# A change to a kernel

A Trainium2 kernel in Tile. Each change is traced through the code before it is run; then its result is given, and at the end why.

## The inputs

From the reference program:

~~~python
D_MODEL = 1024
BATCH = 1
SEQ = 512
DEPTH = 1
CTX_LEN = 256
GRID_W = 64
CONV_W = 1024
CONV_K = 31
LRU_W = 1024
LRU_HEADS = 16
LRU_HD = LRU_W // LRU_HEADS
LRU_CONV_K = 4
LRU_PAD = ((LRU_CONV_K - 1) // 2, LRU_CONV_K // 2)
LRU_C = 8.0
FFN_W = 2560
FFN_K = 3
N_MOD = 6
EPS = 1e-6
IN_W = 2 * CONV_W + 2 * LRU_W + 2 * D_MODEL
SPLIT_IN = (2 * CONV_W, 2 * CONV_W + LRU_W, 2 * CONV_W + 2 * LRU_W)
kernel_name = 'hybrid_conformer_rglru_prefix_dit'
_drawn_inputs = setup_inputs
def setup_inputs(seed: int = 0) -> dict:
    key = jax.random.key(seed)
    ks = jax.random.split(key, 32)
    def nrm(k, shape, scale):
        return jax.random.normal(k, shape, jnp.float32) * scale
    def gain(k, shape):
        return 1.0 + 0.05 * jax.random.normal(k, shape, jnp.float32)
    u = jax.random.uniform(ks[21], (DEPTH, 2, LRU_W), jnp.float32, minval=0.9, maxval=0.999)
    a = u ** (1.0 / LRU_C)
    lam = jnp.log(a) - jnp.log1p(-a)
    return {
        'x': nrm(ks[0], (BATCH, SEQ, D_MODEL), 1.0),
        'c': nrm(ks[1], (BATCH, D_MODEL), 1.0),
        'ctx': nrm(ks[2], (BATCH, CTX_LEN, D_MODEL), 1.0),
        'c_ctx': nrm(ks[3], (D_MODEL,), 1.0),
        'w_ada': nrm(ks[4], (DEPTH, D_MODEL, N_MOD * D_MODEL), 0.5 * D_MODEL ** -0.5),
        'b_ada': nrm(ks[5], (DEPTH, N_MOD * D_MODEL), 0.02),
        'g_pre_mix': gain(ks[6], (DEPTH, D_MODEL)),
        'g_post_mix': gain(ks[7], (DEPTH, D_MODEL)),
        'g_pre_ffn': gain(ks[8], (DEPTH, D_MODEL)),
        'g_post_ffn': gain(ks[9], (DEPTH, D_MODEL)),
        'w_in': nrm(ks[10], (DEPTH, D_MODEL, IN_W), D_MODEL ** -0.5),
        'dw_conv': nrm(ks[11], (DEPTH, CONV_K, CONV_W), CONV_K ** -0.5),
        'ln_conv_g': gain(ks[12], (DEPTH, CONV_W)),
        'ln_conv_b': nrm(ks[13], (DEPTH, CONV_W), 0.02),
        'w_proj_conv': nrm(ks[14], (DEPTH, CONV_W, D_MODEL), CONV_W ** -0.5),
        'lru_conv_w': nrm(ks[15], (DEPTH, LRU_CONV_K, LRU_W), LRU_CONV_K ** -0.5),
        'lru_conv_b': nrm(ks[16], (DEPTH, LRU_W), 0.02),
        'w_rgate': nrm(ks[17], (DEPTH, 2, LRU_HEADS, LRU_HD, LRU_HD), LRU_HD ** -0.5),
        'b_rgate': nrm(ks[18], (DEPTH, 2, LRU_W), 0.02),
        'w_igate': nrm(ks[19], (DEPTH, 2, LRU_HEADS, LRU_HD, LRU_HD), LRU_HD ** -0.5),
        'b_igate': nrm(ks[20], (DEPTH, 2, LRU_W), 0.02),
        'lru_lambda': lam,
        'w_proj_lru': nrm(ks[22], (DEPTH, LRU_W, D_MODEL), LRU_W ** -0.5),
        'w_out': nrm(ks[23], (DEPTH, D_MODEL, D_MODEL), D_MODEL ** -0.5),
        'w_up': nrm(ks[24], (DEPTH, D_MODEL, 2 * FFN_W), D_MODEL ** -0.5),
        'dw_ffn': nrm(ks[25], (DEPTH, FFN_K, FFN_K, 2 * FFN_W), 1.0 / FFN_K),
        'w_down': nrm(ks[26], (DEPTH, FFN_W, D_MODEL), FFN_W ** -0.5),
    }
def setup_inputs(seed=0):
    import zlib
    import numpy as np
    out = dict(_drawn_inputs(seed))
    spreads = {}
    factors = {'g_pre_mix': 3.248,
     'g_post_mix': 3.648,
     'g_pre_ffn': 2.975,
     'g_post_ffn': 3.782,
     'ln_conv_g': 24.687,
     'ln_conv_b': 59.267,
     'lru_conv_b': 2.753,
     'b_rgate': 26.615,
     'b_igate': 23.385}
    for name, (base, spread) in spreads.items():
        noise = np.random.default_rng([zlib.crc32(name.encode()), seed]).standard_normal(out[name].shape)
        drawn = base * np.exp(spread * noise) if base else spread * noise
        out[name] = __import__('jax').numpy.asarray(drawn.astype(out[name].dtype))
    for name, factor in factors.items():
        out[name] = (out[name] * factor).astype(out[name].dtype)
    return out
~~~

## The kernel

This version passes the check below. Parts that the changes do not touch are left out, as marked.

~~~python
from contextlib import ExitStack
import concourse.bass as bass
import concourse.tile as tile
from concourse import mybir
from concourse._compat import with_exitstack
from concourse.masks import make_identity
F32 = mybir.dt.float32
F32R = mybir.dt.float32r
AF = mybir.ActivationFunctionType
ALU = mybir.AluOpType
PSUM = bass.MemoryType.PSUM
D = 1024
NB = 8
T = 512
TC = 256
TA = T + TC
FW = 20
GW = 64
GH = T // GW
EPS = 1e-6
_COLS = [("b_ada", 48), ("g_pre_mix", 8), ("g_post_mix", 8), ("g_pre_ffn", 8), ("g_post_ffn", 8),
         ("ln_g", 8), ("ln_b", 8), ("lru_b", 8), ("b_r", 16), ("b_i", 16), ("lam", 16), ("c", 8), ("c_ctx", 8),
         ("lru_w", 32), ("dw31", 248), ("dw9", 360)]
_OFF = {}
# ... lines 25 to 28 left out
NP = _n
@with_exitstack
def backbone_kernel(es: ExitStack, tc: tile.TileContext, x, ctxt, par, wadq, wada, win, wgate, wpc, wpl, wout,
                    wup, wdn, out):
    nc = tc.nc
    V, S, G, PE = nc.vector, nc.scalar, nc.gpsimd, nc.tensor
    es.enter_context(tc.manual_schedule())
    const = es.enter_context(tc.tile_pool(name="const", bufs=1))
    ring = es.enter_context(tc.tile_pool(name="ring", bufs=1))
    tmp = es.enter_context(tc.tile_pool(name="tmp", bufs=4))
    st = es.enter_context(tc.tile_pool(name="st", bufs=4))
    pa = es.enter_context(tc.tile_pool(name="pa", bufs=1))
    pd = es.enter_context(tc.tile_pool(name="pd", bufs=1))
    es_g = ExitStack()
    pg = es_g.enter_context(tc.tile_pool(name="pg", bufs=1))
    ps_cv = es.enter_context(tc.tile_pool(name="ps_cv", bufs=2, space=PSUM))
    ps_mm = es.enter_context(tc.tile_pool(name="ps_mm", bufs=2, space=PSUM))
    P = const.tile([128, NP], F32, name="P")
    nc.sync.dma_start(out=P, in_=par)
    def col(name, i=0, n=None):
        o, w = _OFF[name]
        return P[:, o + i:o + (w if n is None else i + n)]
    idn = const.tile([128, 128], F32, name="idn")
    make_identity(nc, idn)
    ones = const.tile([128, 128], F32, name="ones")
    G.memset(ones, 1.0)
    mones = const.tile([128, 128], F32, name="mones")
    G.memset(mones, 1.0 / D)
    def flat(t):
        return t.rearrange("p a b -> p (a b)") if len(t.shape) == 3 else t
    def mm2(name):
        return ps_mm.tile([128, 1024], F32, tag="mm2", name=name)
    def mm1(name):
        return ps_mm.tile([128, 512], F32, tag="mm1", name=name)
    turn = [0]
    def mm_any(name):
        turn[0] += 1
        return mm1(name) if turn[0] % 2 else mm2(name)[:, 0:512]
    def cv_tile(name):
        return ps_cv.tile([128, 512], F32, tag="cv", name=name)
    def t_tile(name):
        return tmp.tile([128, 512], F32, tag="t", name=name)
    seq, index, raws, ready, pos = [], {}, {}, {}, {"dma": 0, "cvt": 0}
    def queue(key, src, shape, dst=None, raw=False):
        index[key] = len(seq)
        seq.append((src, shape, dst, raw))
    def dma_to(i):
        while pos["dma"] < min(len(seq), i + 1):
            n = pos["dma"]
            src, shape, _, _ = seq[n]
            if n < 5:
                raws[n] = pq.tile([128] + shape, F32, tag="wa", bufs=10, name="raw")
            else:
                raws[n] = ring.tile([128] + shape, F32, tag="raw", bufs=3, name="raw")
            nc.sync.dma_start(out=raws[n], in_=src)
            pos["dma"] += 1
    def cvt_to(i):
        while pos["cvt"] < min(len(seq), i + 1):
            n = pos["cvt"]
            dma_to(n)
            _, shape, dst, raw = seq[n]
            if raw:
                ready[n] = raws.pop(n)
            else:
                if dst is None:
                    hl = (ring.tile([128] + shape, F32R, tag="whi", bufs=4, name="whi"),
                          ring.tile([128] + shape, F32R, tag="wlo", bufs=4, name="wlo"))
                else:
                    hl = dst()
                t = raws.pop(n)
                S.activation(out=flat(hl[0]), in_=flat(t), func=AF.Copy)
                G.tensor_sub(flat(hl[1]), flat(t), flat(hl[0]))
                ready[n] = hl
            pos["cvt"] += 1
    def W(key, look=2, ahead=2):
        i = index[key]
        cvt_to(i + look)
        dma_to(i + look + ahead)
        return ready[i]
    def mm3(o, lh, ll, rh, rl, first, last):
        PE.matmul(o, lh, rh, start=first, stop=False)
        PE.matmul(o, lh, rl, start=False, stop=False)
        PE.matmul(o, ll, rh, start=False, stop=last)
    def split(src, hi, lo, eng=None):
        S.activation(out=hi, in_=src, func=AF.Copy)
        (eng or V).tensor_sub(lo, src, hi)
    def block(ps, w, rh, rl, ks=range(NB)):
        hi, lo = w
        for k in ks:
            mm3(ps, hi[:, k, :], lo[:, k, :], rh[:, k, :], rl[:, k, :], k == 0, k == NB - 1)
    def rstd_of(ss, name):
        sd = st.tile([128, 1], F32, tag="sd", name="sd" + name)
        S.activation(out=sd, in_=ss, func=AF.Sqrt, scale=1.0 / D, bias=EPS)
        r = st.tile([128, 1], F32, tag="rs", name="rs" + name)
        V.reciprocal(r, sd)
        return r
    es_r = ExitStack()
    ph = es_r.enter_context(tc.tile_pool(name="ph", bufs=1, side="right", reuse_waits="tile"))
    es_q = ExitStack()
    pq = es_q.enter_context(tc.tile_pool(name="pq", bufs=1, side="right", reuse_waits="tile"))
    xs = pg.tile([128, 4, D], F32, tag="g", name="xs")
    xnT = pd.tile([128, NB, T], F32, tag="d", name="xnT")
    Ahi = pa.tile([128, NB, T], F32R, name="Ahi")
    Alo = pa.tile([128, NB, T], F32R, name="Alo")
    chi = ph.tile([128, NB, TC], F32R, name="chi")
    clo = ph.tile([128, NB, TC], F32R, name="clo")
    xcT = pq.tile([128, NB, TC], F32, name="xcT")
    w0h = ph.tile([128, NB, 128], F32R, name="w0h")
    w0l = ph.tile([128, NB, 128], F32R, name="w0l")
    wb = [NB, 128]
    queue(("xr", 0), win[16], wb, lambda: (w0h, w0l))
    queue(("g", 0), win[8], wb)
    queue(("v", 0), win[0], wb)
    queue(("g", 1), win[9], wb)
    queue(("v", 1), win[1], wb)
    for b in range(1, NB):
        queue(("xr", b), win[16 + b], wb)
        queue(("gate", b - 1), wgate[b - 1], [4, 128])
        if b + 1 < NB:
            queue(("g", b + 1), win[9 + b], wb)
            queue(("v", b + 1), win[1 + b], wb)
    for b in range(NB):
        queue(("gt", b), win[24 + b], wb)
        if b == 1:
            queue(("gate", 7), wgate[7], [4, 128])
    for b in range(NB):
        queue(("gb", b), win[40 + b], wb)
        queue(("yb", b), wpl[b], wb)
    for b in range(NB):
        queue(("ga", b), win[32 + b], wb)
    for b in range(NB):
        queue(("ya", b), wpc[b], wb)
        queue(("wa", 3, b), wada[1, :, b, :], [D], raw=True)
        if 1 < b:
            queue(("wo", b - 2), wout[128 * b - 256:128 * b - 128, :], [D], lambda b=b: wo_dst(b - 2))
    for k in (6, 7):
        queue(("wo", k), wout[128 * k:128 * k + 128, :], [D], lambda k=k: wo_dst(k))
    for i in range(FW):
        for s in range(2):
            queue(("up", i, s), wup[i + FW * (1 - s)], wb, (lambda s=s: up_dst(s)) if i == 2 else None)
        if i == 3 or i >= 4 and i % 2 == 0:
            j = 0 if i == 3 else (i - 2) // 2
            queue(("dn", j), wdn[0, j], [2, 512])
    queue(("dn", 9), wdn[0, 9], [2, 512])
    def norm_a(src_rows, slot, junk):
        nc.sync.dma_start(out=slot, in_=src_rows)
        ss = st.tile([128, 1], F32, tag="ss", name="ss")
        S.activation(out=junk, in_=slot, func=AF.Square, accum_out=ss)
        r = rstd_of(ss, "x")
        V.tensor_scalar(out=slot, in0=slot, scalar1=r, scalar2=None, op0=ALU.mult)
    def norm_b(slot, dst):
        for h in range(2):
            ps = cv_tile("tp_ps")
            for k in range(4):
                PE.transpose(ps[:, 128 * k:128 * k + 128], slot[:, 512 * h + 128 * k:512 * h + 128 * k + 128], idn)
            V.tensor_copy(dst[:, 4 * h:4 * h + 4, :], ps.rearrange("p (k t) -> p k t", k=4))
    sT = const.tile([128, NB, 32], F32, name="sT")
    G.memset(sT, 0.0)
    for v, nm in ((0, "c"), (1, "c_ctx")):
        S.activation(out=sT[:, :, v:v + 1], in_=col(nm).unsqueeze(2), func=AF.Silu)
    xrp = []
    for i in range(2):
        t = ph.tile([128, 773], F32, name=f"xrp{i}")
        G.memset(t, 0.0)
        xrp.append(t)
    for t in range(5):
        if t < 4:
            norm_a(x[128 * t:128 * t + 128, :], xs[:, t, :], flat(Alo[:, 2 * t:2 * t + 2, :]))
        if t:
            norm_b(xs[:, t - 1, :], xnT[:, :, 128 * t - 128:128 * t])
    adl = const.tile([128, 48], F32, name="adl")
    adc = const.tile([128, 16], F32, name="adc")
    gsl = const.tile([128, 8], F32, name="gsl")
    gsc = const.tile([128, 8], F32, name="gsc")
    wq = {}
    def ada_load(q):
        for k2 in range(4):
            wq[q, k2] = pq.tile([128, 2, 512], F32, tag="wa", bufs=10, name="wa")
            nc.sync.dma_start(out=wq[q, k2], in_=wadq[q, :, 2 * k2:2 * k2 + 2, :])
    adp = {}
    def ada_mm(q):
        adp[q] = big = cv_tile("ada_ps")
        acc = big[:, 0:128]
        for k2 in range(4):
            w = wq[q, k2]
            for k in range(2):
                for j in range(4):
                    PE.matmul(acc[32 * j:32 * j + 32, :], sT[:, 2 * k2 + k, :], w[:, k, 128 * j:128 * j + 128],
                              start=k2 == 0 and k == 0, stop=k2 == 3 and k == 1)
        adp[q] = big, t_tile("R")
        V.tensor_copy(adp[q][1][:, 0:128], acc)
    def ada_h(q):
        big, R = adp[q]
        tp = big[:, 128:256]
        PE.transpose(tp, R[:, 0:128], idn)
        tv = tp.rearrange("p (m j v) -> p m j v", m=2, j=2)
        for v, dst, gs in ((0, adl, gsl), (1, adc, gsc)):
            V.tensor_add(dst[:, 0:16].rearrange("p (m b) -> p m b", m=2)[:, :, 2 * q:2 * q + 2], tv[:, :, :, v],
                         col("b_ada", 0, 16).rearrange("p (m b) -> p m b", m=2)[:, :, 2 * q:2 * q + 2])
            V.scalar_tensor_tensor(out=gs[:, 2 * q:2 * q + 2], in0=dst[:, 8 + 2 * q:10 + 2 * q], scalar=1.0,
                                   in1=col("g_pre_mix", 2 * q, 2), op0=ALU.add, op1=ALU.mult)
            if v == 0:
                hs = []
                for k in (2 * q, 2 * q + 1):
                    h = t_tile("h")
                    V.tensor_scalar(out=h, in0=xnT[:, k, :], scalar1=gsl[:, k:k + 1], scalar2=adl[:, k:k + 1],
                                    op0=ALU.mult, op1=ALU.add)
                    hs.append(h)
                for k, h in zip((2 * q, 2 * q + 1), hs):
                    split(h, Ahi[:, k, :], Alo[:, k, :])
    def ada_step(k, w, acc):
        s = sT[:, k, 0:1]
        if k == 0:
            V.tensor_scalar(out=acc, in0=w, scalar1=s, scalar2=None, op0=ALU.mult)
        else:
            V.scalar_tensor_tensor(out=acc, in0=w, scalar=s, in1=acc, op0=ALU.mult, op1=ALU.add)
    def ada_cols(m, acc, big=None):
        big = cv_tile("ada_cp") if big is None else big
        for j in range(4):
            PE.matmul(big[32 * j:32 * j + 32, 0:256], ones[:, 0:32], acc[:, 256 * j:256 * j + 256], start=True, stop=True)
        R = t_tile("R2")
        V.tensor_copy(R[:, 0:256], big[:, 0:256])
        tp = big[:, 256:512]
        for q in range(2):
            PE.transpose(tp[:, 128 * q:128 * q + 128], R[:, 128 * q:128 * q + 128], idn)
        V.tensor_add(adl[:, 8 * m:8 * m + 8].rearrange("p (j q) -> p j q", q=2),
                     tp.rearrange("p (q j v) -> p j q v", q=2, j=4)[:, :, :, 0],
                     col("b_ada", 8 * m, 8).rearrange("p (j q) -> p j q", q=2))
    def ada_rows(m, gain, dst, big=None):
        cl = adl[:, 8 * m:8 * m + 8]
        V.tensor_mul(cl, cl, col(gain))
        for n in range(2):
            dg = t_tile("dg")
            for j in range(4):
                V.tensor_scalar(out=dg[:, 128 * j:128 * j + 128], in0=idn, scalar1=cl[:, 4 * n + j:4 * n + j + 1],
                                scalar2=None, op0=ALU.mult)
            ps = cv_tile("row_ps") if big is None else big
            PE.matmul(ps, ones, dg, start=True, stop=True)
            S.activation(out=dst[:, 512 * n:512 * n + 512], in_=ps, func=AF.Copy)
    glu = pg.tile([128, NB, T + 30], F32, tag="g", name="glu")
    G.memset(glu[:, :, 0:15], 0.0)
    G.memset(glu[:, :, T + 15:T + 30], 0.0)
    n_glu = [0]
    def gate_act(ps):
        t = t_tile("tg")
        S.activation(out=t, in_=ps, func=AF.Tanh, scale=0.5)
        return t
    def gate_mul(t, ps, dst):
        V.scalar_tensor_tensor(out=dst, in0=t, scalar=1.0, in1=ps, op0=ALU.add, op1=ALU.mult)
    def glu_mul(t, ps, b):
        gate_mul(t, ps, glu[:, b, 15:15 + T])
        n_glu[0] = b + 1
# ... lines 281 to 284 left out
    def firsts(bl, qs):
        for q in qs:
            for n in bl:
                key, ps = first[n]
                block(ps, ready[index[key]], Ahi, Alo, (2 * q, 2 * q + 1))
# ... lines 290 to 310 left out
    xc_tok = [pq.tile([128, D], F32, tag="wa", bufs=10, name="xc_tok") for _ in range(2)]
# ... lines 312 to 318 left out
    for k in range(0, NB, 2):
        h = t_tile("h").rearrange("p (a t) -> p a t", a=2)
        for a in range(2):
            V.tensor_scalar(out=h[:, a, :], in0=xcT[:, k + a, :], scalar1=gsc[:, k + a:k + a + 1],
                            scalar2=adc[:, k + a:k + a + 1], op0=ALU.mult, op1=ALU.add)
        split(h, chi[:, k:k + 2, :], clo[:, k:k + 2, :])
    wa = [pq.tile([128, D], F32, tag="wa", bufs=10, name="wa2") for _ in range(NB)]
    for k in range(NB):
        nc.sync.dma_start(out=wa[k], in_=wada[0, :, k, :])
    firsts((1, 2, 0, 3, 4), (3,))
    cvt_to(6)
    shalf = const.tile([128, 16], F32, name="shalf")
    nshalf = const.tile([128, 16], F32, name="nshalf")
    y = const.tile([128, 16], F32, name="y")
    lam, e, w, z2 = col("lam"), P[:, _OFF["c"][0]:_OFF["c"][0] + 16], nshalf, shalf
    S.activation(out=e, in_=lam, func=AF.Abs)
    S.activation(out=e, in_=e, func=AF.Exp, scale=-1.0)
    G.tensor_scalar(out=w, in0=e, scalar1=2.0, scalar2=None, op0=ALU.add)
    V.reciprocal(w, w)
    G.tensor_mul(w, w, e)
    G.tensor_mul(z2, w, w)
    terms = [1.0 / (2 * i + 1) for i in range(9)]
    G.tensor_scalar(out=y, in0=z2, scalar1=terms[8], scalar2=terms[7], op0=ALU.mult, op1=ALU.add)
    for i in range(6, -1, -1):
        G.tensor_mul(y, y, z2)
        G.tensor_scalar(out=y, in0=y, scalar1=terms[i], scalar2=None, op0=ALU.add)
    G.tensor_mul(y, y, w)
    G.tensor_scalar(out=e, in0=lam, scalar1=-0.5, scalar2=0.0, op0=ALU.mult, op1=ALU.max)
    G.tensor_add(y, y, e)
    G.tensor_scalar(out=shalf, in0=y, scalar1=8.0, scalar2=None, op0=ALU.mult)
    G.tensor_scalar(out=nshalf, in0=y, scalar1=-8.0, scalar2=None, op0=ALU.mult)
    hb = P[:, _OFF["b_r"][0]:_OFF["b_r"][0] + 32]
    V.tensor_scalar(out=hb, in0=hb, scalar1=0.5, scalar2=None, op0=ALU.mult)
    V.tensor_scalar(out=col("dw31"), in0=col("dw31"), scalar1=0.5, scalar2=None, op0=ALU.mult)
    tb, tcc = gate_act(psB[0]), gate_act(psC[:, 512:1024])
    block(psA[:, T:TA], ready[0], chi, clo)
    for k in range(3):
        ada_step(k, wa[k], wa[0])
    glu_mul(tb, psB[1], 0)
    glu_mul(tcc, psC[:, 0:512], 1)
    ps1 = mm2("xr_ps")
    block(ps1[:, 0:T], W(("xr", 1), 1, 2), Ahi, Alo)
    for k in range(3, NB):
        ada_step(k, wa[k], wa[0])
    ada_cols(2, wa[0])
    es_q.close()
    pl = es_r.enter_context(tc.tile_pool(name="pl", bufs=2, side="right", reuse_waits="tile"))
    lacc = [None]
    def conv31():
        for b0 in range(0, NB, 2):
            while n_glu[0] < b0 + 2:
                yield False
            cv = {}
            for b in (b0, b0 + 1):
                cv[b] = cv_tile("cv31")
                V.tensor_scalar(out=cv[b], in0=glu[:, b, 15:15 + T], scalar1=col("dw31", 31 * b + 15, 1), scalar2=None,
                                op0=ALU.mult)
                yield True
            for k in [i for i in range(1, 31) if i != 15] + [0]:
                for b in (b0, b0 + 1):
                    V.scalar_tensor_tensor(out=cv[b] if k else glu[:, b, 0:T], in0=glu[:, b, k:k + T],
                                           scalar=col("dw31", 31 * b + k, 1), in1=cv[b], op0=ALU.mult, op1=ALU.add)
                    yield True
            if b0 == 2:
                lacc[0] = st.tile([128, T], F32, tag="lnacc", bufs=1, name="lnsum")
                G.tensor_add(lacc[0], glu[:, 0, 0:T], glu[:, 1, 0:T])
            elif b0:
                ln_add(b0 - 2)
        ln_add(NB - 2)
    def ln_add(b0):
        for b in (b0, b0 + 1):
            G.tensor_add(lacc[0], lacc[0], glu[:, b, 0:T])
    rec = pd.tile([128, NB, T], F32, tag="d", name="rec")
    filler = conv31()
    def fill(n):
        for _ in range(n):
            if not next(filler, False):
                return
    xcs, lru = {}, {}
    def xr_post(b, ps):
        pad = xrp[b % 2]
        S.activation(out=pad[:, 1:1 + T], in_=ps[:, 0:T], func=AF.Copy)
        S.activation(out=pad[:, 515:515 + TC], in_=ps[:, T:TA], func=AF.Copy)
        lw = [col("lru_w", 4 * b + k, 1) for k in range(4)]
        xw = pl.tile([128, 770], F32, tag="xw", bufs=1, name="xw")
        S.activation(out=xw, in_=pad[:, 0:770], func=AF.Identity, scale=lw[0], bias=col("lru_b", b, 1))
        for k in (1, 2):
            V.scalar_tensor_tensor(out=xw, in0=pad[:, k:k + 770], scalar=lw[k], in1=xw, op0=ALU.mult, op1=ALU.add)
            fill(1)
        xc = pl.tile([128, TA], F32, tag="xc", name="xc")
        V.scalar_tensor_tensor(out=xc[:, 0:T], in0=pad[:, 3:3 + T], scalar=lw[3], in1=xw[:, 0:T],
                               op0=ALU.mult, op1=ALU.add)
        V.scalar_tensor_tensor(out=xc[:, T:TA], in0=pad[:, 517:517 + TC], scalar=lw[3], in1=xw[:, 514:770],
                               op0=ALU.mult, op1=ALU.add)
        xcs[b] = xc
    def xc_split(b):
        xh = pl.tile([128, TA], F32R, tag="xh", bufs=1, name="xh")
        xl = pl.tile([128, TA], F32R, tag="xl", bufs=1, name="xl")
        split(xcs[b], xh, xl, G)
        xcs[b] = (xcs[b], xh, xl)
    def gates(b, d):
        _, xh, xl = xcs[b]
        gh, gl = ready[index["gate", b]]
        for q in range(2):
            ps = mm2("gate_ps")
            for a0, a1 in ((0, T), (T, TA)):
                mm3(ps[:, a0:a1], gh[:, 2 * d + q, :], gl[:, 2 * d + q, :], xh[:, a0:a1], xl[:, a0:a1], True, True)
            lru[b, d, q] = ps
    def gates_act(b, d):
        i = 8 * d + b
        for q in range(2):
            t = pl.tile([128, TA], F32, tag=f"tg{q}", name=f"tg{q}")
            S.activation(out=t, in_=lru[b, d, q][:, 0:TA], func=AF.Tanh, scale=0.5, bias=hb[:, 16 * q + i:16 * q + i + 1])
            lru[b, d, q] = t
        tr, ti = lru[b, d, 0], lru[b, d, 1]
        a = pl.tile([128, TA], F32, tag="a", name="a")
        S.activation(out=a, in_=tr, func=AF.Exp, scale=nshalf[:, i:i + 1], bias=nshalf[:, i:i + 1])
        S.activation(out=tr, in_=tr, func=AF.Tanh, scale=shalf[:, i:i + 1], bias=shalf[:, i:i + 1])
        e2 = pl.tile([128, TA], F32, tag="e2", name="e2")
        G.tensor_mul(e2, a, a)
        lru[b, d] = (a, e2)
    def gates_dve(b, d):
        tr, ti = lru[b, d, 0], lru[b, d, 1]
        a, e2 = lru[b, d]
        V.scalar_tensor_tensor(out=ti, in0=ti, scalar=1.0, in1=xcs[b][0], op0=ALU.add, op1=ALU.mult)
        fill(1)
        V.scalar_tensor_tensor(out=e2, in0=e2, scalar=1.0, in1=tr, op0=ALU.add, op1=ALU.mult)
    def scans_act(b):
        for d in range(2):
            e2 = lru[b, d][1]
            S.activation(out=e2, in_=e2, func=AF.Sqrt, scale=0.25)
    def scans(b):
        u = []
        for d in range(2):
            (V, G)[d].tensor_mul(lru[b, d, 1], lru[b, d, 1], lru[b, d][1])
            u.append(lru[b, d, 1])
        av = [lru[b, d][0] for d in range(2)]
        hf, hb = lru[b, 0, 0], lru[b, 1, 0]
        V.tensor_tensor_scan(hf[:, T:TA], av[0][:, T:TA], u[0][:, T:TA], 0.0, ALU.mult, ALU.add)
        V.tensor_tensor_scan(rec[:, b, :], av[0][:, 0:T], u[0][:, 0:T], hf[:, TA - 1:TA], ALU.mult, ALU.add)
        V.tensor_tensor_scan(hb[:, TA - 1::-1], av[1][:, TA - 1::-1], u[1][:, TA - 1::-1], 0.0, ALU.mult, ALU.add)
        G.tensor_add(rec[:, b, :], rec[:, b, :], hb[:, 0:T])
    gts = {}
    def gt_block(b):
        gts[b] = mm2("gt_ps")[:, 0:512] if b in (4, 5) else mm1("gt_ps")
        block(gts[b], W(("gt", b)), Ahi, Alo)
    def gt_act(b):
        t = t_tile("ge")
        S.activation(out=t, in_=gts[b], func=AF.Gelu_apprx_tanh)
        gts[b] = t
    def gt_post(b):
        t = gts[b]
        V.tensor_mul(t, t, rec[:, b, :])
        split(t, rgh[:, b, :], rgl[:, b, :], G)
# ... lines 473 to 475 left out
    for b in range(1, NB):
        w = W(("xr", b))
        if b == 1:
            ps = ps1
        else:
            ps = mm2("xr_ps")
            block(ps[:, 0:T], w, Ahi, Alo)
        if b >= 2:
            scans_act(b - 2)
        block(ps[:, T:TA], w, chi, clo)
        if pend is not None:
            glu_mul(*pend)
            pend = None
        if b >= 2:
            scans(b - 2)
        fill(4)
        W(("gate", b - 1))
        if b == 1:
            psg = mm1("g_ps")
            block(psg, W(("g", 2)), Ahi, Alo)
        gates(b - 1, 0)
        xr_post(b, ps)
        gates_act(b - 1, 0)
        if b == 1:
            tg = gate_act(psg)
        elif b + 1 < NB:
            psg = mm1("g_ps")
            block(psg, W(("g", b + 1)), Ahi, Alo)
            tg = gate_act(psg)
        else:
            gt_block(0)
        gates(b - 1, 1)
        gates_dve(b - 1, 0)
        gates_act(b - 1, 1)
        xc_split(b)
        fill(2)
        if b + 1 < NB:
            psv = mm1("v_ps")
            block(psv, W(("v", b + 1)), Ahi, Alo)
            pend = (tg, psv, b + 1)
        else:
            gt_block(1)
        gates_dve(b - 1, 1)
        fill(4)
    W(("gate", 7), 2)
    scans_act(NB - 2)
    gt_act(0)
    gt_act(1)
    gates(7, 0)
    scans(NB - 2)
    gt_block(2)
    gates_act(7, 0)
    fill(2)
    gates(7, 1)
    gt_block(3)
# ... lines 531 to 541 left out
    pw1 = es_o.enter_context(tc.tile_pool(name="pw1", bufs=1, side="right", reuse_waits="tile"))
    es_s = ExitStack()
    prs = es_s.enter_context(tc.tile_pool(name="prs", bufs=1, side="right", reuse_waits="tile"))
    psa = es_s.enter_context(tc.tile_pool(name="psa", bufs=1, side="right", reuse_waits="tile"))
    rgh = prs.tile([128, NB, T], F32R, tag="h", name="rgh")
    rgl = prs.tile([128, NB, T], F32R, tag="l", name="rgl")
    for b in range(4):
        gt_post(b)
    for b in (6, 7):
        gt_block(b)
        gt_act(b - 2)
        gt_post(b - 2)
        fill(5)
    gt_act(6)
    gt_post(6)
    yb = None
    for b in range(NB):
        psg, ps = mm_any("gb_ps"), mm_any("yb_ps")
        block(psg, W(("gb", b)), Ahi, Alo)
        if b == 0:
            gt_act(NB - 1)
            gt_post(NB - 1)
            yb = pd.tile([128, NB, T], F32, tag="d", name="yb")
        fill(7)
        t = gate_act(psg)
        block(ps, W(("yb", b)), rgh, rgl)
        gate_mul(t, ps, yb[:, b, :])
        fill(7)
    gs2 = const.tile([128, 8], F32, name="gs2")
    ggb = pw1.tile([128, D], F32, name="ggb")
    ggb2 = const.tile([128, D], F32, name="ggb2")
    sa = psa.tile([128, NB, T], F32, name="sa")
    sq2 = [None, None]
    def ga_block(b):
        ps = mm_any("ga_ps")
        block(ps, W(("ga", b)), Ahi, Alo)
        S.activation(out=sa[:, b, :], in_=ps, func=AF.Tanh, scale=0.5)
    was = {}
    def ada_dma(k):
        n = k if k < 6 else k - 5
        was[k] = pw1.tile([128, D], F32, tag=f"wo{n // 2}{'hl'[n % 2]}", name="wa")
        nc.sync.dma_start(out=was[k], in_=wada[2, :, k, :])
    for b in range(3):
        ga_block(b)
        fill(7)
    fill(1000)
    cvt_to(index["ga", 5])
    for k in range(6):
        ada_dma(k)
    mean = cv_tile("mean")
    PE.matmul(mean, mones, lacc[0], start=True, stop=True)
    for b in range(NB):
        u = glu[:, b, 0:T]
        V.tensor_sub(u, u, mean)
        if b == 0:
            t = st.tile([128, T], F32, tag="lnacc", bufs=1, name="lnsq")
        else:
            t = ggb[:, 0:T] if b == 1 else t_tile("sq")
        S.activation(out=t, in_=u, func=AF.Square)
        if b < 2:
            sq2[b] = t
        elif b % 2:
            G.tensor_add(sq2[1], sq2[1], t)
        else:
            V.tensor_add(sq2[0], sq2[0], t)
    ga_block(3)
    ga_block(4)
    var = cv_tile("var")
    for i in range(2):
        PE.matmul(var, mones, sq2[i], start=i == 0, stop=i == 1)
    rl = st.tile([128, T], F32, tag="lnacc", bufs=1, name="lnrstd")
    S.activation(out=rl, in_=var, func=AF.Sqrt, bias=EPS)
    V.reciprocal(rl, rl)
    slh = prs.tile([128, NB, T], F32R, tag="h", name="slh")
    sll = prs.tile([128, NB, T], F32R, tag="l", name="sll")
    ga_block(5)
    for b in range(NB):
        u = glu[:, b, 0:T]
        V.tensor_mul(u, u, rl)
        S.activation(out=u, in_=u, func=AF.Silu, scale=col("ln_g", b, 1), bias=col("ln_b", b, 1))
        if b:
            u = glu[:, b - 1, 0:T]
            split(u, slh[:, b - 1, :], sll[:, b - 1, :])
        if b == 3:
            ga_block(6)
    u = glu[:, NB - 1, 0:T]
    split(u, slh[:, NB - 1, :], sll[:, NB - 1, :])
    ga_block(7)
    for k in range(NB):
        ada_step(k, was[k], was[0])
        if 0 < k < 3:
            ada_dma(k + 5)
    wog = pg.tile([128, 4, D], F32R, tag="g", name="wog")
    def wo_dst(k):
        if k < 3:
            return (pw1.tile([128, D], F32R, tag=f"wo{k}h", name=f"wo{k}h"),
                    pw1.tile([128, D], F32R, tag=f"wo{k}l", name=f"wo{k}l"))
        if k < 5:
            return wog[:, 2 * k - 6, :], wog[:, 2 * k - 5, :]
        if k < 6:
            return (ring.tile([128, D], F32R, tag="whi", bufs=4, name="whi"),
                    ring.tile([128, D], F32R, tag="wlo", bufs=4, name="wlo"))
        return pw2.tile([128, D], F32R, name=f"wo{k}h"), pw2.tile([128, D], F32R, name=f"wo{k}l")
    def up_dst(s):
        return (wog[:, 2 * s, :].rearrange("p (a b) -> p a b", a=NB),
                wog[:, 2 * s + 1, :].rearrange("p (a b) -> p a b", a=NB))
    def ya_post(b, ps):
        t = t_tile("mm")
        V.scalar_tensor_tensor(out=t, in0=sa[:, b, :], scalar=1.0, in1=ps, op0=ALU.add, op1=ALU.mult)
        V.tensor_add(t, t, yb[:, b, :])
        split(t, Ahi[:, b, :], Alo[:, b, :])
    for b in range(NB):
        ps = mm_any("ya_ps")
        block(ps, W(("ya", b), 4 if b < 6 else 5 if b < 7 else 1, 1), slh, sll)
        if b == 0:
            ada_cols(4, was[0])
        ya_post(b, ps)
        ada_step(b, ready.pop(index["wa", 3, b]), ggb)
    V.scalar_tensor_tensor(out=gs2, in0=adl[:, 32:40], scalar=1.0, in1=col("g_pre_ffn"), op0=ALU.add, op1=ALU.mult)
    es_s.close()
    es_2 = ExitStack()
    pw2 = es_2.enter_context(tc.tile_pool(name="pw2", bufs=1, side="right", reuse_waits="tile"))
    px = es_2.enter_context(tc.tile_pool(name="px", bufs=2, side="right", reuse_waits="tile"))
    cvt_to(index["wo", 7])
    ada_cols(3, ggb)
    ada_rows(2, "g_post_mix", ggb)
    x2 = pd.tile([128, 4, D], F32, tag="d", name="x2")
    nc.sync.dma_start(out=x2, in_=x.rearrange("(t p) d -> p t d", p=128))
    xns = {}
    def proj(t):
        sl = slice(128 * t, 128 * t + 128)
        ps = mm2("y_ps")
        for k in range(NB):
            wh, wl = ready[index["wo", k]]
            for n in range(2):
                ns = slice(512 * n, 512 * n + 512)
                mm3(ps[:, ns], Ahi[:, k, sl], Alo[:, k, sl], wh[:, ns], wl[:, ns], k == 0, k == NB - 1)
        return ps
    def norm2(t, ps):
        jk = px.tile([128, D], F32, tag="jk", bufs=1, name="jk")
        xw = px.tile([128, D], F32, tag="xw", name="xw2")
        ss = st.tile([128, 1], F32, tag="ss", name="ssy")
        S.activation(out=jk, in_=ps, func=AF.Square, scale=0.5, accum_out=ss)
        V.scalar_tensor_tensor(out=xw, in0=ps, scalar=0.5, in1=ggb, op0=ALU.mult, op1=ALU.mult)
        r = rstd_of(ss, "y")
        V.scalar_tensor_tensor(out=x2[:, t, :], in0=xw, scalar=r, in1=x2[:, t, :], op0=ALU.mult, op1=ALU.add)
        ss = st.tile([128, 1], F32, tag="ss", name="ssx2")
        S.activation(out=jk, in_=x2[:, t, :], func=AF.Square, accum_out=ss)
        r = rstd_of(ss, "h")
        V.tensor_scalar(out=xw, in0=x2[:, t, :], scalar1=r, scalar2=None, op0=ALU.mult)
        xns[t] = xw
    def h2(t):
        sl = slice(128 * t, 128 * t + 128)
        for h in range(2):
            hf = px.tile([128, 4, 128], F32, tag="hf", name="hf")
            tp = cv_tile("h2_ps")
            for k in range(4):
                PE.transpose(tp[:, 128 * k:128 * k + 128], xns[t][:, 512 * h + 128 * k:512 * h + 128 * k + 128], idn)
# ... lines 700 to 713 left out
        ps = proj(t)
# ... lines 715 to 723 left out
        ps = None if i == 0 else mm2("up_ps")
# ... lines 725 to 731 left out
    pz = es.enter_context(tc.tile_pool(name="pz", bufs=1, side="right", reuse_waits="tile"))
    zall = pz.tile([128, 4, GH + 2, GW + 2], F32, tag="z", name="zall")
    G.memset(zall, 0.0)
    zp = [zall[:, i] for i in range(4)]
    def down(i, w, dst, tbs, first, last):
        hi, lo = w
        for t in tbs:
            sl = slice(128 * t, 128 * t + 128)
            mm3(dst[t], ach[:, i, sl], acl[:, i, sl], hi[:, i % 2, :], lo[:, i % 2, :], first, last)
    def down1(i):
        down(i, W(("dn", i // 2)), dn, range(4), i == 0, i == FW - 1)
    zz, cc, fo = {}, {}, {}
    def up_post(i, s, ps):
        z = zp[(2 * i + s) % 4]
        S.activation(out=z[:, 1:1 + GH, 1:1 + GW], in_=ps.rearrange("p (r c) -> p r c", c=GW), func=AF.Copy)
        c = pz.tile([128, GH, GW], F32, tag="cc", bufs=2, name="cc")
        S.activation(out=c, in_=ps.rearrange("p (r c) -> p r c", c=GW), func=AF.Copy,
                     scale=col("dw9", 9 * (i + FW * (1 - s)) + 4, 1))
        zz[i, s], cc[i, s] = z, c
    def act_silu(i):
        S.activation(out=fo[i, 0], in_=fo[i, 0], func=AF.Silu)
    def act_mul(i):
        V.tensor_mul(fo[i, 0], fo[i, 0], fo[i, 1])
        S.activation(out=ach[:, i, :], in_=fo[i, 0], func=AF.Copy)
    def act_lo(i):
        V.tensor_sub(acl[:, i, :], fo[i, 0], ach[:, i, :])
    def conv9(i, hooks):
        cv = [cv_tile("cv9").rearrange("p (r c) -> p r c", c=GW) for _ in range(2)]
# ... lines 760 to 777 left out
    pact = es.enter_context(tc.tile_pool(name="pact", bufs=1, side="right", reuse_waits="tile"))
    ach = pact.tile([128, FW, T], F32R, name="ach")
    acl = pact.tile([128, FW, T], F32R, name="acl")
# ... lines 781 to 804 left out
    w2 = pz.tile([128, 4, 512], F32R, tag="z", name="w2")
    def w2_dst(j):
        if 2 <= j <= 5:
            o = 2 * (j - 2)
            return Ahi[:, o:o + 2, :], Alo[:, o:o + 2, :]
        return w2[:, 0:2, :], w2[:, 2:4, :]
    for j in range(10):
        queue(("d2", j), wdn[1, j], [2, 512], (lambda j=j: w2_dst(j)) if 2 <= j <= 6 else None)
        if j < NB:
            queue(("wa", 5, j), wada[3, :, j, :], [D], raw=True)
    for j in range(2):
        queue(("d2", j + 10), wdn[1, j], [2, 512])
    d2 = [mm1("d2a") for _ in range(2)] + [cv_tile("d2b") for _ in range(2)]
    def final(t):
        ss = st.tile([128, 2], F32, tag="ss2", name="ssf")
        for n, ps in enumerate((dn[t], d2[t])):
            jk = t_tile("jk")
            S.activation(out=jk, in_=ps, func=AF.Square, accum_out=ss[:, n:n + 1])
        s1 = st.tile([128, 1], F32, tag="ss", name="ssum")
        V.tensor_add(s1, ss[:, 0:1], ss[:, 1:2])
        r = rstd_of(s1, "f")
        for n, ps in enumerate((dn[t], d2[t])):
            ns = slice(512 * n, 512 * n + 512)
            o = t_tile("o")
            V.scalar_tensor_tensor(out=o, in0=ps, scalar=r, in1=ggb2[:, ns], op0=ALU.mult, op1=ALU.mult)
            V.tensor_add(o, o, x2[:, t, ns])
            nc.sync.dma_start(out=out[128 * t:128 * t + 128, ns], in_=o)
    for j in range(10):
        w = W(("d2", j), min(4, index["d2", 10] - index["d2", j]))
        if j < NB:
            ada_step(j, ready.pop(index["wa", 5, j]), ggb2)
        for i in (2 * j, 2 * j + 1):
            down(i, w, d2, range(3), i == 0, i == FW - 1)
    cvt_to(index["d2", 10])
    ada_cols(5, ggb2, d2[3])
    ada_rows(5, "g_post_ffn", ggb2, d2[3])
    order = list(range(2, 12))
    for n, j in enumerate(order):
        for i in (2 * j % FW, 2 * j % FW + 1):
            down(i, W(("d2", j), 0, 0), d2, (3,), n == 0 and i % 2 == 0, n == 9 and i % 2 == 1)
        if n < 3:
            final(n)
        if n == 6:
            cvt_to(index["d2", 11])
    final(3)
def _layout(inp):
    import numpy as np
    g = {k: np.asarray(v) for k, v in inp.items()}
    def vec(a):
        return a.reshape(-1, 128).T
    def taps(a):
        k = a.shape[0]
        return a.reshape(k, -1, 128).transpose(2, 1, 0).reshape(128, -1)
    def blocks(w):
        n = w.shape[1] // 128
        return w.reshape(NB, 128, n, 128).transpose(2, 1, 0, 3)
    src = {"b_ada": vec(g["b_ada"][0]), "g_pre_mix": vec(g["g_pre_mix"][0]), "g_post_mix": vec(g["g_post_mix"][0]),
           "g_pre_ffn": vec(g["g_pre_ffn"][0]), "g_post_ffn": vec(g["g_post_ffn"][0]), "ln_g": vec(g["ln_conv_g"][0]),
           "ln_b": vec(g["ln_conv_b"][0]), "lru_b": vec(g["lru_conv_b"][0]), "b_r": vec(g["b_rgate"][0].reshape(-1)),
           "b_i": vec(g["b_igate"][0].reshape(-1)), "lam": vec(g["lru_lambda"][0].reshape(-1)), "c": vec(g["c"][0]),
           "c_ctx": vec(g["c_ctx"]), "lru_w": taps(g["lru_conv_w"][0]), "dw31": taps(g["dw_conv"][0]),
           "dw9": taps(g["dw_ffn"][0].reshape(9, -1))}
    par = np.concatenate([src[n] for n, _ in _COLS], axis=1)
    a6 = g["w_ada"][0].reshape(NB, 128, 6, 4, 2, 128)
    wadq = a6[:, :, 0:2].transpose(3, 1, 0, 2, 4, 5).reshape(4, 128, NB, 512)
    wada = g["w_ada"][0].reshape(NB, 128, 6, D).transpose(2, 1, 0, 3)[2:]
    wg = np.zeros((8, 128, 4, 128), a6.dtype)
    for q, w in enumerate((g["w_rgate"][0], g["w_igate"][0])):
# ... lines 873 to 881 left out
_OUTS = [((T, D), "float32")]
def kernel(**inputs):
# ... lines 884 to 890 left out
    for name, a in _layout(inputs).items():
        arrays[f"in_{name}_dram"] = a
        args.append(nc.dram_tensor(f"in_{name}_dram", a.shape, _mybir.dt.from_np(a.dtype), kind="ExternalInput").ap())
    for i, (shape, dtype) in enumerate(_OUTS):
        dt = _mybir.dt.from_np(_np.dtype(dtype))
        args.append(nc.dram_tensor(f"out_{i}_dram", shape, dt, kind="ExternalOutput").ap())
# ... lines 897 to 901 left out
~~~

## The check

Each version is built for the chip and then run in the instruction-level simulator with its race detector on. The run must end, and the outputs must be finite and agree with the reference within bounds. A version can fail by a data race, a semaphore race, a deadlock, NaN or inf, wrong values, a read of memory that it has not written, or a refusal by the build. The simulator fills memory that was never written with NaN and refuses most reads of bytes that still belong to an earlier tile. Tile gives a tile its slot at its first write; tiles of one tag take their slots in the order in which the code first writes them, while other ready work may be reordered; a deadlock over slots is found when the kernel is built.

## Change 1, to the kernel above

~~~diff
--- before.py
+++ after.py
@@ -147,6 +147,8 @@
         if b + 1 < NB:
             queue(("g", b + 1), win[9 + b], wb)
             queue(("v", b + 1), win[1 + b], wb)
+        for k in range(2 * b - 4, 2 * b - 2) if 2 <= b <= 5 else ():
+            queue(("wa", 3, k), wada[1, :, k, :], [D], raw=True)
     for b in range(NB):
         queue(("gt", b), win[24 + b], wb)
         if b == 1:
@@ -158,7 +160,6 @@
         queue(("ga", b), win[32 + b], wb)
     for b in range(NB):
         queue(("ya", b), wpc[b], wb)
-        queue(("wa", 3, b), wada[1, :, b, :], [D], raw=True)
         if 1 < b:
             queue(("wo", b - 2), wout[128 * b - 256:128 * b - 128, :], [D], lambda b=b: wo_dst(b - 2))
     for k in (6, 7):
@@ -198,6 +199,7 @@
             norm_b(xs[:, t - 1, :], xnT[:, :, 128 * t - 128:128 * t])
     adl = const.tile([128, 48], F32, name="adl")
     adc = const.tile([128, 16], F32, name="adc")
+    ggb = const.tile([128, D], F32, name="ggb")
     gsl = const.tile([128, 8], F32, name="gsl")
     gsc = const.tile([128, 8], F32, name="gsc")
     wq = {}
@@ -353,28 +355,31 @@
     tb, tcc = gate_act(psB[0]), gate_act(psC[:, 512:1024])
     block(psA[:, T:TA], ready[0], chi, clo)
     for k in range(3):
-        ada_step(k, wa[k], wa[0])
+        ada_step(k, wa[k], ggb)
     glu_mul(tb, psB[1], 0)
     glu_mul(tcc, psC[:, 0:512], 1)
     ps1 = mm2("xr_ps")
     block(ps1[:, 0:T], W(("xr", 1), 1, 2), Ahi, Alo)
     for k in range(3, NB):
-        ada_step(k, wa[k], wa[0])
-    ada_cols(2, wa[0])
+        ada_step(k, wa[k], ggb)
     es_q.close()
     pl = es_r.enter_context(tc.tile_pool(name="pl", bufs=2, side="right", reuse_waits="tile"))
     lacc = [None]
     def conv31():
         for b0 in range(0, NB, 2):
-            while n_glu[0] < b0 + 2:
+            while n_glu[0] < b0 + 2 or b0 == 6 and off["k"] < 2 * n_off:
                 yield False
             cv = {}
             for b in (b0, b0 + 1):
                 cv[b] = cv_tile("cv31")
-                V.tensor_scalar(out=cv[b], in0=glu[:, b, 15:15 + T], scalar1=col("dw31", 31 * b + 15, 1), scalar2=None,
-                                op0=ALU.mult)
+                if b0 == 6:
+                    V.scalar_tensor_tensor(out=cv[b], in0=glu[:, b, 15:15 + T], scalar=col("dw31", 31 * b + 15, 1),
+                                           in1=off["acc"][:, 512 * b - 3072:512 * b - 2560], op0=ALU.mult, op1=ALU.add)
+                else:
+                    V.tensor_scalar(out=cv[b], in0=glu[:, b, 15:15 + T], scalar1=col("dw31", 31 * b + 15, 1),
+                                    scalar2=None, op0=ALU.mult)
                 yield True
-            for k in [i for i in range(1, 31) if i != 15] + [0]:
+            for k in [i for i in range(1, 31 - n_off * (b0 == 6)) if i != 15] + [0]:
                 for b in (b0, b0 + 1):
                     V.scalar_tensor_tensor(out=cv[b] if k else glu[:, b, 0:T], in0=glu[:, b, k:k + T],
                                            scalar=col("dw31", 31 * b + k, 1), in1=cv[b], op0=ALU.mult, op1=ALU.add)
@@ -388,6 +393,18 @@
     def ln_add(b0):
         for b in (b0, b0 + 1):
             G.tensor_add(lacc[0], lacc[0], glu[:, b, 0:T])
+    n_off = 12
+    off = {"k": 0}
+    def offload(n):
+        for _ in range(min(n, 2 * n_off - off["k"])):
+            k, b = 30 - off["k"] // 2, 6 + off["k"] % 2
+            sc = col("dw31", 31 * b + k, 1)
+            a = off["acc"][:, 512 * b - 3072:512 * b - 2560]
+            o = a if k == 30 else off["prod"][:, 512 * b - 3072:512 * b - 2560]
+            S.activation(out=o, in_=glu[:, b, k:k + T], func=AF.Copy, scale=sc)
+            if k != 30:
+                G.tensor_add(a, a, o)
+            off["k"] += 1
     rec = pd.tile([128, NB, T], F32, tag="d", name="rec")
     filler = conv31()
     def fill(n):
@@ -504,6 +521,8 @@
             tg = gate_act(psg)
         else:
             gt_block(0)
+        if b == 1:
+            ada_cols(2, ggb, mm1("ada_cp"))
         gates(b - 1, 1)
         gates_dve(b - 1, 0)
         gates_act(b - 1, 1)
@@ -516,7 +535,14 @@
         else:
             gt_block(1)
         gates_dve(b - 1, 1)
-        fill(4)
+        if 2 <= b <= 5:
+            cvt_to(index["wa", 3, 2 * b - 3])
+            for k in (2 * b - 4, 2 * b - 3):
+                ada_step(k, ready.pop(index["wa", 3, k]), ggb)
+        else:
+            fill(4)
+        if b == 6:
+            ada_cols(3, ggb, mm1("ada_cp"))
     W(("gate", 7), 2)
     scans_act(NB - 2)
     gt_act(0)
@@ -545,6 +571,8 @@
     psa = es_s.enter_context(tc.tile_pool(name="psa", bufs=1, side="right", reuse_waits="tile"))
     rgh = prs.tile([128, NB, T], F32R, tag="h", name="rgh")
     rgl = prs.tile([128, NB, T], F32R, tag="l", name="rgl")
+    off["acc"] = pw1.tile([128, D], F32, tag="wo2h", name="off_acc")
+    off["prod"] = pw1.tile([128, D], F32, tag="wo2l", name="off_prod")
     for b in range(4):
         gt_post(b)
     for b in (6, 7):
@@ -552,6 +580,7 @@
         gt_act(b - 2)
         gt_post(b - 2)
         fill(5)
+        offload(2)
     gt_act(6)
     gt_post(6)
     yb = None
@@ -563,74 +592,86 @@
             gt_post(NB - 1)
             yb = pd.tile([128, NB, T], F32, tag="d", name="yb")
         fill(7)
+        offload(2)
         t = gate_act(psg)
         block(ps, W(("yb", b)), rgh, rgl)
         gate_mul(t, ps, yb[:, b, :])
         fill(7)
+        offload(2)
     gs2 = const.tile([128, 8], F32, name="gs2")
-    ggb = pw1.tile([128, D], F32, name="ggb")
-    ggb2 = const.tile([128, D], F32, name="ggb2")
     sa = psa.tile([128, NB, T], F32, name="sa")
     sq2 = [None, None]
-    def ga_block(b):
-        ps = mm_any("ga_ps")
-        block(ps, W(("ga", b)), Ahi, Alo)
-        S.activation(out=sa[:, b, :], in_=ps, func=AF.Tanh, scale=0.5)
+    gap = {}
+    def ga_mm(b, ks=range(NB)):
+        if b not in gap:
+            gap[b] = mm_any("ga_ps"), W(("ga", b))
+        block(*gap[b], Ahi, Alo, ks)
+    def ga_act(b):
+        S.activation(out=sa[:, b, :], in_=gap[b][0], func=AF.Tanh, scale=0.5)
     was = {}
     def ada_dma(k):
-        n = k if k < 6 else k - 5
-        was[k] = pw1.tile([128, D], F32, tag=f"wo{n // 2}{'hl'[n % 2]}", name="wa")
+        was[k] = pw1.tile([128, D], F32, tag=f"wo{k // 2 % 2}{'hl'[k % 2]}", name="wa")
         nc.sync.dma_start(out=was[k], in_=wada[2, :, k, :])
-    for b in range(3):
-        ga_block(b)
+    def ada4(ks):
+        for k in ks:
+            ada_step(k, was[k], ggb)
+            if k < 4:
+                ada_dma(k + 4)
+    for b in range(4):
+        ga_mm(b)
+        if b:
+            ga_act(b - 1)
         fill(7)
     fill(1000)
-    cvt_to(index["ga", 5])
-    for k in range(6):
+    for k in range(4):
         ada_dma(k)
     mean = cv_tile("mean")
     PE.matmul(mean, mones, lacc[0], start=True, stop=True)
+    ga_act(3)
+    ga_mm(4)
+    ga_mm(5, range(4))
+    sq = prs.tile([128, NB, T], F32, tag="l", name="sq")
     for b in range(NB):
         u = glu[:, b, 0:T]
         V.tensor_sub(u, u, mean)
-        if b == 0:
-            t = st.tile([128, T], F32, tag="lnacc", bufs=1, name="lnsq")
-        else:
-            t = ggb[:, 0:T] if b == 1 else t_tile("sq")
-        S.activation(out=t, in_=u, func=AF.Square)
-        if b < 2:
-            sq2[b] = t
-        elif b % 2:
-            G.tensor_add(sq2[1], sq2[1], t)
-        else:
-            V.tensor_add(sq2[0], sq2[0], t)
-    ga_block(3)
-    ga_block(4)
-    var = cv_tile("var")
-    for i in range(2):
-        PE.matmul(var, mones, sq2[i], start=i == 0, stop=i == 1)
-    rl = st.tile([128, T], F32, tag="lnacc", bufs=1, name="lnrstd")
-    S.activation(out=rl, in_=var, func=AF.Sqrt, bias=EPS)
-    V.reciprocal(rl, rl)
+        S.activation(out=sq[:, b, :], in_=u, func=AF.Square)
+        if b > 1 and b % 2:
+            G.tensor_add(sq[:, 1, :], sq[:, 1, :], sq[:, b, :])
+        if b > 2 and b % 2:
+            V.tensor_add(sq[:, 0, :], sq[:, 0, :], sq[:, b - 1, :])
+    big = cv_tile("var")
+    for t in range(4):
+        for i in range(2):
+            PE.matmul(big[:, t:t + 1], sq[:, i, 128 * t:128 * t + 128], mones[:, 0:1], start=i == 0, stop=i == 1)
+    ga_mm(5, range(4, NB))
+    rv = st.tile([128, 4], F32, tag="rv", bufs=1, name="rv")
+    S.activation(out=rv, in_=big[:, 0:4], func=AF.Sqrt, bias=EPS)
+    V.reciprocal(rv, rv)
+    dg = t_tile("dg")
+    for t in range(4):
+        V.tensor_scalar(out=dg[:, 128 * t:128 * t + 128], in0=idn, scalar1=rv[:, t:t + 1], scalar2=None, op0=ALU.mult)
+    rl = cv_tile("rstd")
+    PE.matmul(rl, ones, dg, start=True, stop=True)
+    ga_mm(6)
     slh = prs.tile([128, NB, T], F32R, tag="h", name="slh")
     sll = prs.tile([128, NB, T], F32R, tag="l", name="sll")
-    ga_block(5)
+    def ln_lo(b):
+        V.tensor_sub(sll[:, b, :], glu[:, b, 0:T], slh[:, b, :])
     for b in range(NB):
         u = glu[:, b, 0:T]
         V.tensor_mul(u, u, rl)
         S.activation(out=u, in_=u, func=AF.Silu, scale=col("ln_g", b, 1), bias=col("ln_b", b, 1))
-        if b:
-            u = glu[:, b - 1, 0:T]
-            split(u, slh[:, b - 1, :], sll[:, b - 1, :])
+        S.activation(out=slh[:, b, :], in_=u, func=AF.Copy)
+        if b > 1:
+            ln_lo(b - 2)
         if b == 3:
-            ga_block(6)
-    u = glu[:, NB - 1, 0:T]
-    split(u, slh[:, NB - 1, :], sll[:, NB - 1, :])
-    ga_block(7)
-    for k in range(NB):
-        ada_step(k, was[k], was[0])
-        if 0 < k < 3:
-            ada_dma(k + 5)
+            ga_mm(7)
+        if b == 5:
+            cvt_to(index["ya", 0])
+    ln_lo(6)
+    ln_lo(7)
+    for b in range(4, NB):
+        ga_act(b)
     wog = pg.tile([128, 4, D], F32R, tag="g", name="wog")
     def wo_dst(k):
         if k < 3:
@@ -652,18 +693,18 @@
         split(t, Ahi[:, b, :], Alo[:, b, :])
     for b in range(NB):
         ps = mm_any("ya_ps")
-        block(ps, W(("ya", b), 4 if b < 6 else 5 if b < 7 else 1, 1), slh, sll)
-        if b == 0:
-            ada_cols(4, was[0])
+        block(ps, W(("ya", b), 1 if b < 2 else 2 if b < 6 else 3 if b < 7 else 1, 1), slh, sll)
+        if b < 3:
+            ada4(range(3 * b, min(NB, 3 * b + 3)))
         ya_post(b, ps)
-        ada_step(b, ready.pop(index["wa", 3, b]), ggb)
+        if b == 3:
+            ada_cols(4, ggb)
     V.scalar_tensor_tensor(out=gs2, in0=adl[:, 32:40], scalar=1.0, in1=col("g_pre_ffn"), op0=ALU.add, op1=ALU.mult)
     es_s.close()
     es_2 = ExitStack()
     pw2 = es_2.enter_context(tc.tile_pool(name="pw2", bufs=1, side="right", reuse_waits="tile"))
     px = es_2.enter_context(tc.tile_pool(name="px", bufs=2, side="right", reuse_waits="tile"))
     cvt_to(index["wo", 7])
-    ada_cols(3, ggb)
     ada_rows(2, "g_post_mix", ggb)
     x2 = pd.tile([128, 4, D], F32, tag="d", name="x2")
     nc.sync.dma_start(out=x2, in_=x.rearrange("(t p) d -> p t d", p=128))
@@ -826,18 +867,18 @@
         for n, ps in enumerate((dn[t], d2[t])):
             ns = slice(512 * n, 512 * n + 512)
             o = t_tile("o")
-            V.scalar_tensor_tensor(out=o, in0=ps, scalar=r, in1=ggb2[:, ns], op0=ALU.mult, op1=ALU.mult)
+            V.scalar_tensor_tensor(out=o, in0=ps, scalar=r, in1=ggb[:, ns], op0=ALU.mult, op1=ALU.mult)
             V.tensor_add(o, o, x2[:, t, ns])
             nc.sync.dma_start(out=out[128 * t:128 * t + 128, ns], in_=o)
     for j in range(10):
         w = W(("d2", j), min(4, index["d2", 10] - index["d2", j]))
         if j < NB:
-            ada_step(j, ready.pop(index["wa", 5, j]), ggb2)
+            ada_step(j, ready.pop(index["wa", 5, j]), ggb)
         for i in (2 * j, 2 * j + 1):
             down(i, w, d2, range(3), i == 0, i == FW - 1)
     cvt_to(index["d2", 10])
-    ada_cols(5, ggb2, d2[3])
-    ada_rows(5, "g_post_ffn", ggb2, d2[3])
+    ada_cols(5, ggb, d2[3])
+    ada_rows(5, "g_post_ffn", ggb, d2[3])
     order = list(range(2, 12))
     for n, j in enumerate(order):
         for i in (2 * j % FW, 2 * j % FW + 1):
~~~

### Trace

**Step 1. Hunks in order.**
- The queue moves `("wa", 3, k)` from the `ya` group into the `xr` group, two entries for each b in 2..5 (tag `raw`, 3 slots).
- `ggb` moves from `pw1` to `const`; `ggb2` disappears.
- The m=2 accumulation goes to `ggb`, and `ada_cols(2)` moves to b == 1 on an `mm1` bank.
- `conv31` gives up 12 taps of blocks 6 and 7 to `offload` (S and G), using `off["acc"]`/`off["prod"]` in tags `wo2h`/`wo2l`.
- m=3 steps go into the b loop, `ada_cols(3)` to b == 6.
- `ga_block` becomes `ga_mm`/`ga_act`; `was` uses tags wo0 and wo1 only.
- Layer-norm statistics use `sq` (tag `l`), four one-column matmuls, `rv`, and `rl` in PSUM.
- Lookahead in the `ya` loop changes; the last user becomes `ggb`.

**Step 2. Queue indices.** For b = 2, `range(0, 2)` gives k 0,1; b = 3 gives 2,3; b = 5 gives 6,7. All eight appear once. The reads use `index["wa", 3, 2 * b - 3]`, with k = 2b-4 and 2b-3 popped: the same pairs. The first five entries still go to `pq`, since the new ones follow b = 2.

**Step 3. Can the three raw slots lock?** With v3 at i, wa0 is i+1, wa1 i+2, xr3 i+3, gate2 i+4. `W(("v", 3))` calls `cvt_to(i+2)` and `dma_to(i+4)`. xr3 takes the slot of v3, already converted. gate2 takes the slot of wa0, freed by `ada_step(0, ...)` at the end of b = 2. Its conversion is written only at `W(("xr", 3))`, so neither S nor G stands in front of that step waiting for gate2. `ada_step(0)` needs `ggb` free after `ada_cols(2)` at b = 1. No cycle. At b = 6 no wa entries follow v7, so xr7 and gate6 convert into the slots of xr6 and gate5, whose reads are written before `W(("v", 7))`.

**Step 4. Does `ggb` carry the right contents?** First write: `ada_step(0, wa[0], ggb)` with k == 0, which overwrites. Steps 1..7 follow, before `es_q.close()`, so the `pq` tiles have all their readers. `ada_cols(2, ggb, ...)` at b = 1 precedes the m=3 overwrite at b = 2. m=3 ends at b = 5, and `ada_cols(3)` runs at b = 6. m=4: `range(0,3)`, `range(3,6)`, `range(6,8)` at ya 0..2, then `ada_cols(4)` at b == 3. Then `ada_rows(2, ..., ggb)`, read by `norm2`, then m=5 from k == 0 in the d2 loop. Each is a tracked hazard on one tile. `wada` starts at m=2, so rows 0..3 match m 2..5. `ggb` replaces a 4096-byte `const` tile of the same shape, while `pw1` loses 4096 bytes; `st` gains only the tiny `rv`.

**Step 5. `mm1` banks.** b = 1: psg, ada_cp, psv. psv takes the slot of psg, whose reader `gate_act(psg)` is already written; the next psg takes ada_cp after its V reads. b = 6: psg, psv, ada_cp (psg's slot); gt0 at b = 7 takes psv's, read by `glu_mul(*pend)` earlier in that trip; gt1 takes ada_cp's. The columns 0:256 and 256:512 fit the 512-wide tile, and the transposes wait for R, hence for the copy out.

**Step 6. Taps.** off k = 0 gives tap 30 for block 6, off k = 1 tap 30 for block 7; off k = 23 gives tap 19. `range(1, 19)` without 15, plus 15 and 0, covers the rest exactly once. Slices: b = 6 is 0:512, b = 7 is 512:1024. `acc` halves are first written at tap 30 by S, then added by G, all SBUF. The conv start reads `acc` from SBUF and writes PSUM on V, both legal; a `[P,1]` scale on Copy is an ordinary pointer scale.

**Step 7. Does the generator ever stay stalled?** Offload calls: two in the `(6, 7)` loop, sixteen in the yb loop; the cap 24 is reached at the twelfth call, b = 4. A stall yields False and `fill` merely returns. At `fill(1000)` `off["k"]` is 24 and `n_glu` is 8, so the filler runs out. Block 7 of `glu` is written at b = 7, before the first offload, and the overwriting tap 0 comes after all of them. Closed by `off["k"] < 2 * n_off`.

**Step 8. `ga` banks and weights.** mm_any has been called 16 times, so ga0 is mm1, ga1 mm2, alternately. ga4 needs ga0's slot (`ga_act(0)` done), ga5 ga1's, ga6 ga2's, ga7 ga3's (`ga_act(3)` written before). ya0 needs ga4's, and `ga_act(4)` precedes. Weights: at ga5, ga7 converts into ga3's slot; ga6 brings ya0 into ga4's; ga7 brings ya1 into ga5's, whose second half is written earlier. The ga5 group is open across the var matmuls, but in another bank, so their `start` cannot clear its bits.

**Step 9. Variance.** `sq[1]` collects 3,5,7; `sq[0]` collects 2,4,6 at b = 3,5,7. `big[:, t:t+1]` holds the token sums over partitions divided by D. Four groups share one bank. The Trainium skill's PSUM page says a first matmul clears the bits of its whole bank, on the quadrants it writes, and not the data, so these groups, which each start and write the same partitions, must not interleave: t0 i0, t0 i1, t1 i0 is safe. Could t1 i0 overtake t0 i1, which waits for G? Two TensorE instructions on one bank are kept in queue order, and matmuls complete in program order, so it stays sequential. `dg` is diag(rv) per t, and `ones` transposed times it gives rv[j,t] in every partition: correct. `V.tensor_mul(u, u, rl)` has one PSUM input.

**Step 10. Slots around it.** cv: mean, var, rstd in mean's slot after the eight subtractions, then ada_cp in var's. Tag `l`: rgl, sq, sll; sll's first write needs rl, which needs the matmuls reading sq[0] and sq[1], and the other sq rows were consumed in those sums. `ln_lo` covers 0..5 in the loop, 6 and 7 after.

**Step 11. `ya` loop.** Indices: ya0 0, ya1 1, ya2 2, wo0 3, ya3 4, wo1 5, ya4 6, wo2 7, ya5 8, wo3 9, ya6 10, wo4 11, ya7 12, wo5 13, wo6 14. wo0 converts at b = 2 into wo0h/l, last held by was[4], was[5], stepped at b = 1. wo1 converts at b = 3, after steps 6 and 7 at b = 2. wo2 needs off_acc and off_prod, long read. At b = 6 look 3 stops at wo5; b = 7 look 1 also stops at 13, so `pw2` is not touched before it exists. `wo_dst` is defined before index 3 converts; `W(("ga", 7))` only fetches wo0.

**Step 12. Left out.** Parts of the pool handover, the up loop and the rest of `conv9` are unseen; nothing is inferred from them.

**Step 13. Weighing.** No fault stands. The riskiest new access is the four-column variance bank, closed by the nested `for t`/`for i` order with TensorE queue order; the next is the raw slot held by wa0, closed by the `ada_step` written before its successor's conversion. The forecast is a pass.

Verdict before the run: it passes the check (chance of passing: 87 in 100).

### Result

The version passed the check.

## Why change 1 passed

A near version deadlocked:

~~~text
DeadlockException: Deadlock detected!
Tile raw_983 (needed by I-984, InstDMACopy from kernel.py::83) is waiting for a slot of tag 'raw' (without tag= or offset=, a tile's tag is its name) of pool 'ring' (bufs=3); all of that tag's slots are held by raw_830, raw_837, raw_946.
Tile ada_cp_899 (needed by I-900, InstMatmult from kernel.py::250) is waiting for a slot of tag 'cv' of pool 'ps_cv' (bufs=2); all of that tag's slots are held by cv31_780, cv31_783.
If the tiles on a line above must be live at the same time, raise bufs= for their tag or give some of them another tag.
  line 938, in kernel: with _tile.TileContext(nc) as tc:
~~~

From that version to this one:

~~~diff
--- before.py
+++ after.py
@@ -523,5 +523,5 @@
             gt_block(0)
         if b == 1:
-            ada_cols(2, ggb)
+            ada_cols(2, ggb, mm1("ada_cp"))
         gates(b - 1, 1)
         gates_dve(b - 1, 0)
~~~

The easiest place to break was the moved `ada_cols(2, ggb, mm1("ada_cp"))` at b == 1. The passing kernel called `ada_cols(2, wa[0])` before `conv31` existed, so the default `cv_tile("ada_cp")` met no tap accumulators.

At b == 1 the filler has begun. `fill(4)` and the two `fill(1)` in each `xr_post` call issue at least 8 of the 62 instructions of blocks 0 and 1, and both `cv` slots hold their accumulators. The count includes the `xr_post` call for block 0, which must stand in the lines left out, since `gates(0, 0)` reads `xcs[0]`. The last readers, the k == 0 taps, are written later.

In the near version `ada_cols(2, ggb)` asks for a third `cv` tile. The message says it: `ada_cp_899` waits, and `cv31_780` and `cv31_783` hold the slots. Behind its matmuls stands `V.tensor_copy(R[:, 0:256], big[:, 0:256])`, ahead of the remaining taps on VectorE in the written order, which `tc.manual_schedule()` keeps. So the slots are never freed. The message's `raw` line is likely a consequence.

The deciding rule comes from the message and the code: `cv` has two slots, both held by tiles that end later. Passing `mm1("ada_cp")` takes the bank from a tag whose earlier tiles have readers already written.

The trace in hindsight. The forecast was right. Step 5 decided it: it followed the `mm1` slots through b == 1 and b == 6 and found the earlier readers that it names already written. It did not say why the bank had to leave `cv`; step 10 counted `cv` only from mean onward, so the accumulators that fill both slots at b == 1 went unmentioned. Step 3 closed the raw slots on `ada_cols(2)` finishing, which rests on step 5. Step 13 named the variance bank and a raw slot as riskiest, while the near run points to `cv`. Step 1 miscounts the variance matmuls: the loops write eight, in four one-column groups of two, as step 9 treats them. Step 12 listed left-out lines without resting on them. The result settles in the simulator the variance order and the slot handovers; the chip is not run.

To carry over. When a call that takes a PSUM tile moves into a stretch where an interleaved generator holds that tag's slots, count the live tiles of the tag and check that their last readers are written before the new first write.
